# A change to a kernel

A Trainium2 kernel in raw Bass. Each change is traced through the code before it is run; then its result is given, and at the end why.

## The inputs

From the reference program:

~~~python
D_MODEL = 2048
BATCH = 1
SEQ = 256
DEPTH = 2
N_MIXERS = 2
N_META = 16
BLOCK = 128
WINDOW = 128
A_HEAD_DIM = 64
A_Q_HEADS = D_MODEL // A_HEAD_DIM
A_KV_HEADS = A_Q_HEADS // 8
A_GROUP = A_Q_HEADS // A_KV_HEADS
A_WIDTH = A_Q_HEADS * A_HEAD_DIM
A_KV_WIDTH = A_KV_HEADS * A_HEAD_DIM
A_IN = 2 * A_WIDTH + 2 * A_KV_WIDTH
B_HEAD_DIM = 128
B_HEADS = D_MODEL // B_HEAD_DIM
B_WIDTH = B_HEADS * B_HEAD_DIM
B_IN = 4 * B_WIDTH
B_PAD = BLOCK - N_META
N_BUCKETS = 32
MAX_DISTANCE = 128
N_A_LAYERS = (DEPTH + 1) // 2
N_B_LAYERS = DEPTH // 2
DEEPNORM_ALPHA = (2.0 * DEPTH) ** 0.25
DEEPNORM_BETA = (8.0 * DEPTH) ** -0.25
LN_EPS = 1e-5
NEG = -1e30
kernel_name = "hybrid_swa_sink_stickbreak_deepnorm"
_drawn_inputs = setup_inputs
def setup_inputs(seed: int = 0) -> dict:
    key = jax.random.key(seed)
    ks = jax.random.split(key, 10)
    f32 = jnp.float32
    nrm = jax.random.normal
    x = nrm(ks[0], (BATCH, SEQ, D_MODEL), f32)
    meta_tokens = nrm(ks[1], (N_META, D_MODEL), f32)
    rel_bias = 0.5 * nrm(ks[2], (N_BUCKETS, A_Q_HEADS), f32)
    w_in_a = nrm(ks[3], (N_A_LAYERS, D_MODEL, A_IN), f32) * D_MODEL ** -0.5
    sinks_a = 0.5 * nrm(ks[4], (N_A_LAYERS, A_Q_HEADS), f32)
    w_out_a = nrm(ks[5], (N_A_LAYERS, A_WIDTH, D_MODEL), f32) * (A_WIDTH ** -0.5 * DEEPNORM_BETA)
    w_in_b = nrm(ks[6], (N_B_LAYERS, D_MODEL, B_IN), f32) * D_MODEL ** -0.5
    w_out_b = nrm(ks[7], (N_B_LAYERS, B_WIDTH, D_MODEL), f32) * (B_WIDTH ** -0.5 * DEEPNORM_BETA)
    ln_g = 1.0 + 0.02 * nrm(ks[8], (DEPTH, D_MODEL), f32)
    ln_b = 0.02 * nrm(ks[9], (DEPTH, D_MODEL), f32)
    return {"x": x, "meta_tokens": meta_tokens, "rel_bias": rel_bias,
            "w_in_a": w_in_a, "sinks_a": sinks_a, "w_out_a": w_out_a,
            "w_in_b": w_in_b, "w_out_b": w_out_b, "ln_g": ln_g, "ln_b": ln_b}
def setup_inputs(seed=0):
    import zlib
    import numpy as np
    out = dict(_drawn_inputs(seed))
    spreads = {}
    factors = {'rel_bias': 3.276, 'sinks_a': 35.307}
    for name, (base, spread) in spreads.items():
        noise = np.random.default_rng([zlib.crc32(name.encode()), seed]).standard_normal(out[name].shape)
        drawn = base * np.exp(spread * noise) if base else spread * noise
        out[name] = __import__('jax').numpy.asarray(drawn.astype(out[name].dtype))
    for name, factor in factors.items():
        out[name] = (out[name] * factor).astype(out[name].dtype)
    return out
~~~

## The kernel

This version passes the check below. Parts that the changes do not touch are left out, as marked.

~~~python
import numpy as np
import concourse.bass as bass
from concourse import mybir
from contextlib import ExitStack
D = 2048
# ... lines 6 to 11 stand in the diff
CW = 256
ALPHA = (2.0 * 2) ** 0.25
EPS = 1e-5
NEG = -1e30
BIG = 3e38
A_HD = 64
A_SCALE = A_HD ** -0.5
B_SCALE = 128 ** -0.5
# ... lines 20 to 28 left out
B_KEYS = (slice(0, SEQ), slice(T + META, 2 * T))
B_ENDS = slice(T - 64, T + 64)
B_Q1, B_Q2 = BLK - META, SEQ - META
# ... lines 32 to 35 left out
P_OUT_A = P_Q0 + 2 * A_ITERS
P_B = P_OUT_A + D // CW
B_ITERS = 8
P_OUT_B = P_B + 4 * B_ITERS
# ... lines 40 to 46 left out
QUARTER = KT // 4
ROW_ITERS = D // RW
def trunk(nc, xT, chunks, rel_bias, sinks, onehot, tab_mask, consts, ln_cols, ln_rows, table, out):
    f32, f32r = mybir.dt.float32, mybir.dt.float32r
    ALU, ACT, AX = mybir.AluOpType, mybir.ActivationFunctionType, mybir.AxisListType
    with ExitStack() as ctx:
        def sb(name, shape, dt=f32):
            return ctx.enter_context(nc.sbuf_tensor(name, shape, dt))
        def sem(name):
            return ctx.enter_context(nc.semaphore(name))
        raw = sb("raw", [128, RAW_SLOTS, HALF, CW])
# ... lines 58 to 66 stand in the diff
        ident_r = sb("ident_r", [128, 128], f32r)
        cap = sb("cap", [128, 256 + 2 * META])
        neg_upper_r = sb("neg_upper_r", [128, 128], f32r)
        neg_ones_r = sb("neg_ones_r", [128, 128], f32r)
        mean_w = sb("mean_w", [128, 128])
        ln_gb = sb("ln_gb", [128, 2, KT])
        parts_r = sb("parts_r", [128, 2, B_Z2], f32r)
# ... lines 74 to 76 left out
        k_hi_cur, k_lo_cur = og_hi[:, KT - 1, :], og_lo[:, KT - 1, :]
        small = sb("small", [128, 7, 12])
# ... lines 79 to 81 left out
        work = sb("work", [128, WORK])
# ... lines 83 to 95 left out
        a = carve([("q", (2, T)), ("gate", (2, T)), ("og", (T,)), ("kT", (2, T)), ("V", (2, 256)), ("VL", (256,)),
                   ("V_cur", (2, 128)), ("VL_cur", (128,)), ("bias", (4, SW)), ("t", (4, SW)),
# ... lines 98 to 103 left out
        ln = carve([("skip", (3400,)), ("shift", (T,)), ("pair", (T,)), ("c_sum", (T,)), ("sq_sum", (T,)), ("sq", (2, T)),
                    ("mu", (T,)), ("m2", (T,)), ("var", (T,)), ("rstd", (T,)), ("tmp", (T,))])
        b = carve([("q", (2, SEQ)), ("kT", (2 * T,)), ("vT", (2 * T,)), ("V", (2, 256)), ("V_last", (128,)),
                   ("w", (B_Z2,)), ("sp", (B_Z2,)), ("gate", (2, SEQ)), ("og", (SEQ,))])
# ... lines 108 to 111 left out
        fold = small.rearrange("p a b -> p (a b)")[:, 8:16].rearrange("p (a b) -> p a b", b=2)
        bank = [ctx.enter_context(nc.psum_tensor(f"bank{n}", [128, 512], f32)) for n in range(8)]
        acc = bank[0:2]
        scores = bank[2:4]
        pt_bank, tab_bank, o_a = bank[4:6], bank[6], bank[7]
        z_bank, o_b, v_turned = bank[2:4], bank[5].rearrange("p (a b) -> p a b", b=SEQ), bank[6]
        row_acc = [bank[2 * j:2 * j + 2] for j in range(ROW_ITERS)]
        last_acc = (bank[7], bank[4])
        k_acc_0 = bank[5:7]
        v_acc = bank[2:4]
        mean_rows, sq_rows = bank[2][:, 0:T], bank[3][:, 0:T]
        B_SLOTS = (0, 2, 1, 3)
        def split_views(P, half, layer_b=False):
            at = 2 * half_slot(P) + half
            if layer_b or isinstance(P, int) and P >= P_B + 2:
                at = B_SLOTS[at]
            return w_hi[:, at, :, :], w_lo[:, at, :, :]
        def scores_at(i, c):
            if isinstance(i, int) and i == 0 and c >= 2:
# ... lines 131 to 133 left out
        raw_loaded = [sem(f"raw_loaded{s}") for s in range(RAW_SLOTS)]
        hi_ready, lo_ready, half_used = sem("hi_ready"), sem("lo_ready"), sem("half_used")
        tile_full = [sem("tile_full0"), sem("tile_full1")]
        tile_free = [sem("tile_free0"), sem("tile_free1")]
        x_loaded = [sem(f"x_loaded{n}") for n in range(8)]
        kv_loaded = [sem(f"kv_loaded{n}") for n in range(10)]
        kv_first, kv_hi, kv_lo = sem("kv_first"), sem("kv_hi"), sem("kv_lo")
        table_loaded, table_parts = sem("table_loaded"), sem("table_parts")
        consts_loaded, setup_loaded, consts_ready = sem("consts_loaded"), sem("setup_loaded"), sem("consts_ready")
        banks_cleared = sem("banks_cleared")
        x_hi_ready, x_lo_ready = sem("x_hi_ready"), sem("x_lo_ready")
        tab_psum, tab_ready, tab_stored, bias_loaded = (sem("tab_psum"), sem("tab_ready"), sem("tab_stored"),
                                                        sem("bias_loaded"))
        sink_ready, q_hi_ready, q_lo_ready = sem("sink_ready"), sem("q_hi_ready"), sem("q_lo_ready")
        vt_ready, v_copied, k_staged, v_staged = sem("vt_ready"), sem("v_copied"), sem("k_staged"), sem("v_staged")
        scores_ready, scores_read, max_ready, shift_step = (sem("scores_ready"), sem("scores_read"),
                                                            sem("max_ready"), sem("shift_step"))
        probs_exp, norm_step, probs_ready = sem("probs_exp"), sem("norm_step"), sem("probs_ready")
        pt_cleared, pt_ready, pt_copied, pv_done = sem("pt_cleared"), sem("pt_ready"), sem("pt_copied"), sem("pv_done")
        gate_exp, o_read, og_hi_ready, og_lo_ready = (sem("gate_exp"), sem("o_read"), sem("og_hi_ready"),
                                                      sem("og_lo_ready"))
        pair_sum, mean_ready, shift_ready = sem("pair_sum"), sem("mean_ready"), sem("shift_ready")
        c_ready, c_summed, sq_ready, sq_summed = sem("c_ready"), sem("c_summed"), sem("sq_ready"), sem("sq_summed")
        ln_step, normed, h_offset = sem("ln_step"), sem("normed"), sem("h_offset")
# ... lines 158 to 163 stand in the diff
        gateb_exp, gateb_den, rs_guess = sem("gateb_exp"), sem("gateb_den"), sem("rs_guess")
        quarter_used = sem("quarter_used")
        ht_ready, r_ready, rows_loaded = sem("ht_ready"), sem("r_ready"), sem("rows_loaded")
        summed, fin_step, out_ready, stored = sem("summed"), sem("fin_step"), sem("out_ready"), sem("stored")
        row_gb_loaded, r_scaled, stats_ready = sem("row_gb_loaded"), sem("r_scaled"), sem("stats_ready")
        stats_turned, stats_copied, sums_ready, act_out = (sem("stats_turned"), sem("stats_copied"),
                                                           sem("sums_ready"), sem("act_out"))
        centred, last_full, last_rows = sem("centred"), sem("last_full"), sem("last_rows")
# ... lines 172 to 190 left out
        def _(sp):
            def load(n, slot):
                sp.dma_start(raw[:, slot, :, :].rearrange("p t c -> p (t c)"), chunks[n]) \
                  .then_inc(raw_loaded[slot], 16)
            for n, cut in enumerate(X_PARTS):
                if n >= X_EARLY:
                    sp.dma_start(h[:, slice(*cut), :], xT[:, slice(*cut), :]).then_inc(x_loaded[n], 16)
                for m in KV_ORDER[n]:
                    if m < len(KV_PARTS):
                        lo, hi = KV_PARTS[m]
                        src = chunks[lo // 4][:, (lo % 4) * 2 * CW:(lo % 4 + hi - lo) * 2 * CW]
                        dst = kv_raw[:, lo:hi, :, :].rearrange("p k s c -> p (k s c)")
                    else:
                        chunk, lo, hi = KV_1_PARTS[m - len(KV_PARTS)]
                        src, dst = chunks[chunk][:, lo * CW:hi * CW], \
                            kv_1_raw[chunk][:, lo:hi, :].rearrange("p k c -> p (k c)")
                    sp.dma_start(dst, src).then_inc(kv_loaded[m], 16)
            for s in range(RAW_SLOTS):
                sp.wait_ge(kv_lo, (4, 8)[s])
                load(2 * RAW_SLOTS + s, s)
            with sp.Fori(3, N_CHUNKS // RAW_SLOTS) as r:
                for s in range(RAW_SLOTS):
                    sp.wait_ge(lo_ready, RAW_SLOTS * (r - 1) + s - 3)
                    load(RAW_SLOTS * r + s, s)
            def store(j, c, ready, count):
                sp.wait_ge(ready, count)
# ... lines 217 to 224 left out
            sp.wait_ge(stored, 16 * 8)
        @block.tensor
        def _(pe):
            mm = nc.tensor.matmul
            def project(P, m_hi, m_lo, cols, x_from=None, between=None, token_major=False, late=None,
                        banks=None, free_at=None, early=None, layer_b=False, x_pairs=None):
                for half in range(2):
# ... lines 232 to 236 left out
                    for u, k in order:
# ... lines 238 to 242 left out
                        if kt == 0 and not banks:
                            pe.wait_ge(tile_free[u], P if free_at is None else free_at)
                        if x_pairs and u == 0 and kt % 2 == 0:
                            pe.wait_ge(x_lo_ready, x_pairs + kt // 2 + 1)
# ... lines 247 to 262 left out
                        if kt == KT - 1:
                            last.then_inc(tile_full[u], 1)
# ... lines 265 to 278 left out
            def x_arrived(kt):
                if kt in [lo for lo, _ in X_PARTS]:
                    pe.wait_ge(x_lo_ready, [lo for lo, _ in X_PARTS].index(kt) + 1)
            def term_by_term(k):
# ... lines 283 to 285 left out
                pe.wait_ge(x_hi_ready, part + 1)
# ... lines 287 to 292 left out
                pe.wait_ge(x_lo_ready, part + 1)
# ... lines 294 to 307 left out
            for k in range(HALF):
# ... lines 309 to 311 left out
                for u in range(2):
                    last = first_terms(2, u, k)
                    if k == HALF - 1:
                        last.then_inc(tile_full[u], 1)
            for u in range(2):
# ... lines 317 to 322 left out
                last.then_inc(tile_full[u], 1)
# ... lines 324 to 329 left out
            def values_a():
                pe.wait_ge(banks_cleared, 2)
                pe.wait_ge(consts_loaded, 16 * 3)
                for u in range(2):
                    turn_value_a(u)
            def turn_value_a(u):
                pe.wait_ge(tile_free[u], P_V + 1)
# ... lines 337 to 477 left out
            def statistics():
# ... lines 479 to 481 left out
                mm(sq_rows, mean_w[:], ln["sq_sum"], start=True, stop=True).then_inc(mean_ready, 1)
            def queries_and_keys_0():
# ... lines 484 to 486 left out
                pe.wait_ge(gb_lo, 1)
                for half in range(2):
                    for k in range(HALF):
# ... lines 490 to 498 left out
                        if k == 0:
                            pe.wait_ge(lo_ready, 2 * (P_B + 1) + half - 3)
                        if kt == 0:
                            tiles = [tiles[0], tiles[2], tiles[3], tiles[1]]
                        pe.wait_ge(x_lo_ready, X_A + kt + 1)
                        for n, (o, whi, wlo, xh, xl, u) in enumerate(tiles):
                            if kt == 0 and n % 3 == 0:
                                pe.wait_ge(tile_free[u], P_B)
# ... lines 507 to 509 left out
                            if kt == KT - 1:
                                last.then_inc(tile_full[u], 1)
# ... lines 512 to 535 left out
            def residual_rows():
                pe.wait_ge(h_offset, KT)
                pe.wait_ge(o_read, O_A + KT)
# ... lines 539 to 547 left out
                pe.wait_ge(og_lo_ready, O_A + KT)
# ... lines 549 to 562 left out
            for j in range(ROW_ITERS - 1):
                if j == 1:
                    pe.wait_ge(r_ready, 8)
                for c in range(4):
                    quarter_arrived(j, c)
                    for u in range(2):
                        if j == 0 and c == 0:
                            pe.wait_ge(tile_free[u], P_OUT_B)
                        last = row_quarter(row_acc[j][u], u, c, slice(0, RW))
                        if c == 3:
                            last.then_inc(tile_full[u], 1)
# ... lines 574 to 581 left out
            pe.wait_ge(tile_free[0], P_OUT_B + 3)
# ... lines 583 to 590 left out
            pe.wait_ge(tile_free[0], P_OUT_B + 3)
            pe.wait_ge(stats_ready, 2)
            nc.tensor.transpose(acc[0][0:2, 0:128], stats, ident[:]).then_inc(stats_turned, 1)
# ... lines 594 to 600 left out
        def wait_slot_free(eng, P, half):
            if isinstance(P, int) and (P, half) in FREE:
                eng.wait_ge(*FREE[P, half])
            else:
                eng.wait_ge(half_used if half == 0 else tile_full[1], P - 1)
        def step_done(eng, n):
            if n == HALF // 2 - 1:
                eng.wait_ge(half_used, P_B + 2)
            elif n == HALF - 1:
                eng.wait_ge(tile_full[1], P_B + 2)
# ... lines 611 to 613 left out
        def _(act):
# ... lines 615 to 618 left out
            def split_hi(P, half, layer_b=False):
                act.wait_ge(raw_loaded[half], 16 * (P - 1))
                wait_slot_free(act, P, half)
                A(split_views(P, half, layer_b)[0], raw[:, half, :, :], ACT.Copy).then_inc(hi_ready, 1)
            def evac(P, u, dst, cols, scale=1.0):
                act.wait_ge(tile_full[u], P + 1)
                src = v_acc if isinstance(P, int) and P == P_V else acc
                A(dst, src[u][:, cols], ACT.Copy, scale=scale).then_inc(tile_free[u], 1)
            def x_part(n):
                act.wait_ge(x_loaded[n], 16)
                cut = slice(*X_PARTS[n])
                A(x_hi[:, cut, :], h[:, cut, :], ACT.Copy).then_inc(x_hi_ready, 1)
            def guess_rstd(y, v, ready, at, done):
# ... lines 632 to 634 left out
                A(y, y, ACT.Exp, scale=-0.5).then_inc(rs_guess, 1)
            def kv_part_hi(n):
# ... lines 637 to 639 left out
                for r, h_part, _ in kv_views(n):
                    A(h_part, r, ACT.Copy).then_inc(kv_hi, 1)
# ... lines 642 to 645 left out
            split_hi(2, 0)
# ... lines 647 to 649 left out
            A(rel_hi, setup["rel"][0:32, :], ACT.Copy).then_inc(table_parts, 1)
            A(onehot_r, setup["onehot"][0:32, :], ACT.Copy).then_inc(table_parts, 1)
            split_hi(2, 1)
            for u in range(2):
                evac(P_V, u, a["gate"][:, u, :], slice(0, T))
            split_hi(3, 0)
            act.wait_ge(setup_loaded, 16 * 3)
            flat = setup["consts"].rearrange("p a b -> p (a b)")
# ... lines 658 to 665 stand in the diff
                  pt_bank[u][:, 0:256].rearrange("p (a b) -> p a b", b=128), ACT.Copy).then_inc(v_copied, 1)
                A(a["VL"][0:16, u * 128:(u + 1) * 128], pt_bank[u][0:16, 256:384], ACT.Copy).then_inc(v_copied, 1)
            split_hi(3, 1)
            def queries(P, i, us=range(2)):
                if not (isinstance(i, int) and i == 0):
                    act.wait_ge(q_lo_ready, i)
                for u in us:
                    evac(P, u, backwards(a["q"][:, u, :]), slice(0, T), A_SCALE)
            def queries_hi(i):
                act.wait_ge(tile_free[1], P_Q0 + 1 if isinstance(i, int) and i == 0 else P_Q0 + 2 * i)
                A(q_hi, a["q"], ACT.Copy).then_inc(q_hi_ready, 1)
            queries(P_Q0, 0)
            queries_hi(0)
            split_hi(4, 0)
            split_hi(4, 1)
            def exps(i, cs=range(4)):
                act.wait_ge(shift_step, 2 * (i + 1))
                for c in cs:
                    for s, (lo, n, rows) in enumerate(((0, 272, 128), (272, 144, 128), (416, 16, 16))):
                        col = 4 * s + c
                        t = a["t"][0:rows, c, lo:lo + n]
                        A(t, t, ACT.Exp, bias=neg_max[0:rows, col:col + 1],
# ... lines 688 to 690 left out
            def copies(i, pair):
                n = 2 * i + pair
                if not (isinstance(n, int) and n == 0):
                    act.wait_ge(pv_done, 2 * n)
                for b in range(2):
                    act.wait_ge(pt_ready, 2 * n + b + 1)
                    A(a["pt"][:, b, :], pt_bank[b][:, 0:SW], ACT.Copy).then_inc(pt_copied, 1)
            def gate_tanh(P, i):
                for u in range(2):
                    act.wait_ge(tile_full[u], P + 1)
                    if not (isinstance(i, int) and i == 0):
                        act.wait_ge(o_read, 2 * i)
                    A(a["gate"][:, u, :], acc[u][:, 0:T], ACT.Tanh, scale=0.5).then_inc(gate_exp, 1)
            def gated_hi(i, pair):
                act.wait_ge(o_read, 2 * i + pair + 1)
                A(og_hi[:, 2 * i + pair, :], a["og"], ACT.Copy).then_inc(og_hi_ready, 1)
# ... lines 707 to 713 left out
            def body_a(i, last):
                Pg = P_Q0 + 2 * i
                if isinstance(i, int) and i == 1:
                    copies(i - 1, 0)
                    split_hi(Pg + 2, 0)
                else:
                    split_hi(Pg + 2, 0)
# ... lines 721 to 725 left out
                split_hi(Pg + 2, 1)
                exps(i)
                if not last:
                    split_hi(Pg + 3, 0)
                if last:
                    gated_hi(i - 1, 1)
                    gate_tanh(Pg + 1, i)
                    split_hi(Pg + 3, 0)
                else:
                    queries(Pg + 1, i + 1)
                split_hi(Pg + 3, 1)
# ... lines 737 to 746 left out
            def square(t, u, ready, count):
                act.wait_ge(ready, count)
                if not (isinstance(t, int) and t + u < 2):
                    act.wait_ge(sq_summed, t + u - 1)
                A(ln["sq"][:, u, :], h[:, t + u, :], ACT.Square).then_inc(sq_ready, 1)
            split_hi(P_OUT_A + 2, 0)
            split_hi(P_OUT_A + 2, 1)
# ... lines 754 to 762 stand in the diff
                split_hi(P + 2, 0)
                for u in range(2):
# ... lines 765 to 770 stand in the diff
                act.wait_ge(normed, n + 1)
                for t in (2 * n, 2 * n + 1):
                    gain, bias = (ln_gb[:, m, t:t + 1] for m in range(2))
# ... lines 774 to 787 stand in the diff
                if u:
# ... lines 789 to 796 stand in the diff
                    split_hi(P + 2, 0, True)
                    for u in range(2):
                        evac(P, u, b["q"][:, u, :], slice(0, SEQ), B_SCALE)
                    split_hi(P + 2, 1, True)
                    split_hi(P + 3, 0, True)
                    for u in range(2):
                        act.wait_ge(tile_full[u], P + 2)
                        if u:
                            A(b["kT"][:, T:T + META], acc[u][:, SEQ:T], ACT.Copy)
                        A(b["kT"][:, B_KEYS[u]] if u else b["kT"][:, 0:T], acc[u][:, 0:SEQ if u else T], ACT.Copy) \
# ... lines 807 to 814 stand in the diff
                for n, (z, w) in enumerate(parts):
                    act.wait_ge(z_capped, 3 * i + 2 * n + 1)
                    A(w, z, ACT.Abs).then_inc(sp_abs, 1)
                for n, (z, w) in enumerate(parts):
                    act.wait_ge(sp_abs, 2 * i + n + 1)
                    A(w, w, ACT.Exp, scale=-1.0).then_inc(sp_exp, 1)
                for n, (z, w) in enumerate(parts):
                    act.wait_ge(sp_exp, 2 * i + n + 1)
                    A(w, w, ACT.Ln, bias=1.0).then_inc(sp_ln, 1)
                for u in range(2):
# ... lines 825 to 830 stand in the diff
                for n, (z, w) in enumerate(parts):
                    act.wait_ge(tail_ready, 2 * i + n + 1)
                    A(w, z, ACT.Exp).then_inc(pt_copied, 1)
                act.wait_ge(vtb_ready, 2 * i + 1)
                A(b["V"].rearrange("p a b -> p (a b)"), v_turned[:], ACT.Copy).then_inc(vb_copied, 1)
                act.wait_ge(vtb_ready, 2 * i + 2)
                A(b["V_last"], bank[5][:, 0:128], ACT.Copy).then_inc(vb_copied, 1)
                for u in range(2):
                    act.wait_ge(tile_full[u], P + 3 + 1)
                    A(b["gate"][:, u, :], acc[u][:, 0:SEQ], ACT.Exp, scale=-1.0).then_inc(gateb_exp, 1)
                split_hi(P + 5, 1, True)
                for u in range(2):
                    act.wait_ge(o_read, O_A + 2 * i + u + 1)
                    A(og_hi[:, 2 * i + u, 0:SEQ], b["og"], ACT.Copy).then_inc(og_hi_ready, 1)
# ... lines 845 to 847 left out
            act.wait_ge(og_lo_ready, O_A + KT)
            act.dma_start(f["gb"], ln_rows.to_broadcast([128, 2, D])).then_inc(rows_loaded, 16)
            for n in range(8):
                j, tg = n // 4, n % 4
                act.wait_ge(ht_ready, n + 1)
                A(f["r"][:, j, tg * 512:(tg + 1) * 512], bank[2 + n % 6][:], ACT.Copy, scale=ALPHA) \
                    .then_inc(r_ready, 1)
            act.dma_start(row_gb, ln_rows[0, :, 0:1024]).then_inc(row_gb_loaded, 16)
            for j in range(ROW_ITERS - 1):
                for c in range(4):
                    act.wait_ge(raw_loaded[c % 2], 16 * (P_OUT_B + 2 * j + c // 2 + 1))
                    act.wait_ge(*((quarter_used, 3 * j + c + 1) if c < 3 else (tile_full[1], P_OUT_B + j + 1)))
                    A(w_hi[:, B_SLOTS[c], :, :], raw[:, c % 2, :, :], ACT.Copy).then_inc(hi_ready, 1)
# ... lines 861 to 863 left out
            A(stats_row, acc[0][0:2, 0:128], ACT.Copy).then_inc(stats_copied, 1)
            act.wait_ge(fin_step, 10)
            for c in range(2):
                act.wait_ge(sums_ready, c + 1)
                A(f["r"][:, 1, c * 512:(c + 1) * 512], bank[2 + c][:], ACT.Identity, scale=bn_mv[:, 1, 2:3]) \
                    .then_inc(act_out, 1)
        @block.vector
        def _(dve):
            V = nc.vector
            def split_lo(P, half, layer_b=False):
                hi_part, lo_part = split_views(P, half, layer_b)
                dve.wait_ge(raw_loaded[half], 16 * (P - 1))
                dve.wait_ge(hi_ready, 2 * P + half - 3)
                V.tensor_tensor(lo_part, raw[:, half, :, :], hi_part.bitcast(f32), ALU.subtract) \
                 .then_inc(lo_ready, 1)
            def x_rest(n):
                cut = slice(*X_PARTS[n])
                dve.wait_ge(x_hi_ready, n + 1)
                V.tensor_tensor(x_lo[:, cut, :], h[:, cut, :], x_hi[:, cut, :].bitcast(f32), ALU.subtract) \
                 .then_inc(x_lo_ready, 1)
# ... lines 884 to 886 left out
            def kv_part_lo(n):
                dve.wait_ge(kv_loaded[n], 16)
                for m, (r, h_part, l_part) in enumerate(kv_views(n)):
                    dve.wait_ge(kv_hi, kv_step(n) + m)
                    V.tensor_tensor(l_part, r, h_part.bitcast(f32), ALU.subtract).then_inc(kv_lo, 1)
# ... lines 892 to 896 left out
            V.tensor_tensor(first_lo, first_raw, first_hi.bitcast(f32), ALU.subtract).then_inc(kv_lo, 1)
# ... lines 898 to 903 left out
            split_lo(2, 0)
            dve.wait_ge(table_parts, 1)
            V.tensor_tensor(rel_lo, setup["rel"][0:32, :], rel_hi.bitcast(f32), ALU.subtract).then_inc(table_parts, 1)
            split_lo(2, 1)
# ... lines 908 to 912 left out
                            ALU.add).then_inc(tab_ready, 1)
            V.tensor_scalar(neg_sink, setup["sink"], -1.0, None, ALU.mult).then_inc(sink_ready, 1)
            def queries_lo(i):
                dve.wait_ge(q_hi_ready, i + 1)
                V.tensor_tensor(q_lo, a["q"], q_hi.bitcast(f32), ALU.subtract).then_inc(q_lo_ready, 1)
            split_lo(3, 0)
# ... lines 919 to 927 stand in the diff
            def row_maxima(i):
                dve.wait_ge(bias_loaded, 80 * (i + 1))
                for c in range(4):
                    if c % 2 == 0 and not (isinstance(i, int) and i == 0):
                        dve.wait_ge(pt_ready, 4 * i - 2 + c)
                    dve.wait_ge(scores_ready, 4 * i + c + 1)
                    V.tensor_tensor(a["t"][:, c, 0:416], scores_at(i, c)[:, 0:416], a["bias"][:, c, 0:416],
                                    ALU.add).then_inc(scores_read, 1)
                    V.tensor_tensor(a["t"][0:16, c, 416:432], scores_at(i, c)[0:16, 416:432],
                                    a["bias"][0:16, c, 416:432], ALU.add).then_inc(scores_read, 1)
                dve.wait_ge(scores_read, 8 * (i + 1))
                if not (isinstance(i, int) and i == 0):
# ... lines 940 to 945 left out
                V.scalar_tensor_tensor(neg_max, row_max, -1.0, sink, ALU.mult, ALU.min).then_inc(shift_step, 1)
                dve.wait_ge(shift_step, 2 * i + 1)
                V.tensor_tensor(sink_shift, neg_max, sink, ALU.subtract).then_inc(shift_step, 1)
            def normalise(i):
# ... lines 950 to 954 left out
                for c in range(4):
                    for s, (lo, n, rows) in enumerate(BLOCKS):
                        col = 4 * s + c
                        t = a["t"][0:rows, c, lo:lo + n]
                        V.tensor_scalar(t, t, rinv[0:rows, col:col + 1], None, ALU.mult).then_inc(probs_ready, 1)
            def gates(P, i):
                for u in range(2):
                    dve.wait_ge(gate_exp, 2 * i + u + 1)
                    g = a["gate"][:, u, :]
                    V.scalar_tensor_tensor(g, g, 1.0, acc[u][:, 0:T], ALU.add, ALU.mult).then_inc(tile_free[u], 1)
            def gated(P, i, pair):
                dve.wait_ge(pv_done, 4 * i + 2 * pair + 2)
                dve.wait_ge(tile_free[pair], P + 1)
                if pair or not (isinstance(i, int) and i == 0):
                    dve.wait_ge(og_lo_ready, 2 * i + pair)
                V.scalar_tensor_tensor(a["og"], backwards(o_a[:, 0:T]), 0.5, a["gate"][:, pair, :],
                                       ALU.mult, ALU.mult).then_inc(o_read, 1)
            def gated_lo(i, pair):
# ... lines 973 to 975 left out
                V.tensor_tensor(og_lo[:, t, :], a["og"], og_hi[:, t, :].bitcast(f32),
                                ALU.subtract).then_inc(og_lo_ready, 1)
# ... lines 978 to 986 left out
            def body_a(i, last):
# ... lines 988 to 996 left out
                split_lo(Pg + 2, 1)
# ... lines 998 to 1003 left out
                split_lo(Pg + 3, 0)
                split_lo(Pg + 3, 1)
# ... lines 1006 to 1014 left out
            def residual(P, u, t):
                dve.wait_ge(tile_full[u], P + 1)
                V.scalar_tensor_tensor(h[:, t, :], h[:, t, :], ALPHA, acc[u][:, 0:T], ALU.mult, ALU.add) \
                 .then_inc(tile_free[u], 1)
                dve.wait_ge(tile_free[u], P + 1)
            def shifted(t):
                V.tensor_tensor(h[:, t, :], h[:, t, :], ln["shift"], ALU.subtract).then_inc(c_ready, 1)
                dve.wait_ge(c_ready, t + 1)
                V.tensor_tensor(ln["c_sum"], ln["c_sum"], h[:, t, :], ALU.add).then_inc(c_summed, 1)
                dve.wait_ge(c_summed, t + 1)
            def squared(t, u):
                dve.wait_ge(sq_ready, t + 1)
                V.tensor_tensor(ln["sq_sum"], ln["sq_sum"], ln["sq"][:, u, :], ALU.add).then_inc(sq_summed, 1)
                dve.wait_ge(sq_summed, t + 1)
            def prepared(t):
                V.scalar_tensor_tensor(h[:, t, :], h[:, t, :], ALPHA, ln["shift"], ALU.mult, ALU.subtract) \
                 .then_inc(prepared_rows, 1)
            def combined(P, u, t):
                dve.wait_ge(tile_full[u], P + 1)
                dve.wait_ge(prepared_rows, t - 1)
# ... lines 1035 to 1046 stand in the diff
                    if P < P_B - 1:
                        prepared(t + 2 + u)
                for u in range(2):
# ... lines 1050 to 1057 stand in the diff
            for u in range(2):
                residual(P_OUT_A, u, u)
            V.tensor_tensor(ln["pair"], h[:, 0, :], h[:, 1, :], ALU.add).then_inc(pair_sum, 1)
            split_lo(P_OUT_A + 2, 0)
            split_lo(P_OUT_A + 2, 1)
            dve.wait_ge(shift_ready, 1)
            for u in range(2):
                shifted(u)
            for u in range(2):
# ... lines 1067 to 1072 stand in the diff
            def newton(y, v, tmp, step, at):
                V.tensor_tensor(tmp, v, y, ALU.mult).then_inc(step, 1)
                dve.wait_ge(step, at + 1)
                V.scalar_tensor_tensor(tmp, tmp, -0.5, y, ALU.mult, ALU.mult).then_inc(step, 1)
                dve.wait_ge(step, at + 2)
                V.scalar_tensor_tensor(y, tmp, 1.5, y, ALU.add, ALU.mult).then_inc(step, 1)
# ... lines 1079 to 1089 stand in the diff
            def on_pair(row):
                return row.rearrange("p (a t) -> p a t", a=1).to_broadcast([128, 2, T])
            def centre(n):
                hh = h[:, 2 * n:2 * n + 2, :]
                V.tensor_tensor(hh, hh, on_pair(ln["mu"]), ALU.subtract).then_inc(rows_centred, 1)
            def scaled(n):
                hh = h[:, 2 * n:2 * n + 2, :]
                dve.wait_ge(rows_centred, n + 1)
                V.tensor_tensor(hh, hh, on_pair(ln["rstd"]), ALU.mult).then_inc(normed, 1)
            def rest(n):
                pair = slice(2 * n, 2 * n + 2)
                step_done(dve, n)
                dve.wait_ge(x_hi_ready, X_A + KT + 2 * n + 2)
# ... lines 1103 to 1142 stand in the diff
                    V.tensor_tensor(z, z, cap[:, 0:256].rearrange("p (a b) -> p a b", b=128), ALU.min) \
# ... lines 1144 to 1150 stand in the diff
                for n, (z, w, s) in enumerate(parts):
                    dve.wait_ge(sp_ln, 2 * i + n + 1)
                    V.scalar_tensor_tensor(s, z, 0.0, w, ALU.max, ALU.add).then_inc(sp_ready, 1)
                for u in range(2):
                    dve.wait_ge(sp_hi_ready, 2 * i + u + 1)
                    V.tensor_tensor(sp_lo[:, B_HEADS[u]], b["sp"][:, B_HEADS[u]], sp_hi[:, B_HEADS[u]].bitcast(f32),
                                    ALU.subtract).then_inc(sp_lo_ready, 1)
                v_acc = v_acc_0 if isinstance(i, int) else acc
                for u in range(2):
                    dve.wait_ge(tile_full[u], P + 3)
                    if u:
# ... lines 1162 to 1169 stand in the diff
                    dve.wait_ge(gateb_exp, 2 * i + u + 1)
                    V.tensor_scalar(b["gate"][:, u, :], b["gate"][:, u, :], 1.0, None, ALU.add) \
                     .then_inc(gateb_den, 1)
                    dve.wait_ge(gateb_den, 4 * i + 2 * u + 1)
                    V.reciprocal(b["gate"][:, u, :], b["gate"][:, u, :]).then_inc(gateb_den, 1)
                    dve.wait_ge(gateb_den, 4 * i + 2 * u + 2)
                    V.tensor_tensor(b["gate"][:, u, :], acc[u][:, 0:SEQ], b["gate"][:, u, :], ALU.mult) \
                     .then_inc(tile_free[u], 1)
                split_lo(P + 5, 1, True)
                for u in range(2):
                    dve.wait_ge(pv_done, PV_A + 2 * i + u + 1)
                    dve.wait_ge(tile_free[u], P + 4)
                    dve.wait_ge(og_lo_ready, O_A + 2 * i + u)
                    V.tensor_tensor(b["og"], o_b[:, u, :], b["gate"][:, u, :], ALU.mult).then_inc(o_read, 1)
                    dve.wait_ge(o_read, O_A + 2 * i + u + 1)
                    dve.wait_ge(og_hi_ready, O_A + 2 * i + u + 1)
                    V.tensor_tensor(og_lo[:, 2 * i + u, 0:SEQ], b["og"], og_hi[:, 2 * i + u, 0:SEQ].bitcast(f32),
                                    ALU.subtract).then_inc(og_lo_ready, 1)
# ... lines 1188 to 1191 left out
            def out_cols(u, j):
                r = f["r"][:, u, RW * j:RW * (j + 1)]
                dve.wait_ge(tile_full[u], P_OUT_B + j + 1)
                V.tensor_tensor(r, row_acc[j][u][:], r, ALU.add).then_inc(tile_free[u], 1)
                dve.wait_ge(tile_free[u], P_OUT_B + j + 1)
                V.bn_stats(bn_out[:, u, j, :], r).then_inc(summed, 1)
            for j in range(ROW_ITERS - 1):
                P = P_OUT_B + 2 * (j + 1)
                split_lo(P, 0)
                split_lo(P, 1)
                split_lo(P + 1, 0)
                for u in range(2):
                    out_cols(u, j)
                split_lo(P + 1, 1)
            def last_cols(u):
                groups = ((row_acc[ROW_ITERS - 1][0], RW),) if u == 0 else ((last_acc[0], CW), (last_acc[1], CW))
                for n, (o, width) in enumerate(groups):
                    r = f["r"][:, u, D - RW + CW * n:D - RW + CW * n + width]
                    dve.wait_ge(last_full, u + n + 1)
                    V.tensor_tensor(r, o[:, 0:width], r, ALU.add).then_inc(last_rows, 1)
# ... lines 1212 to 1223 left out
            def normalise_tokens(u, cs):
                def step(c, second):
                    cut = slice(c * 512, (c + 1) * 512)
                    r = f["r"][:, u, cut]
                    if not second:
                        V.scalar_tensor_tensor(r, r, bn_mv[:, u, 0:1], f["gb"][:, 0, cut],
                                               ALU.subtract, ALU.mult).then_inc(centred, 1)
                    else:
                        dve.wait_ge(centred, 4 * u + c - cs[0] + 1)
                        V.scalar_tensor_tensor(r, r, bn_mv[:, u, 2:3], f["gb"][:, 1, cut],
                                               ALU.mult, ALU.add).then_inc(out_ready, 1)
# ... lines 1235 to 1244 left out
            for c in range(2):
                V.tensor_tensor(scaled_r[:, c * 512:(c + 1) * 512], f["r"][:, 1, c * 512:(c + 1) * 512],
                                f["gb"][:, 0, c * 512:(c + 1) * 512], ALU.mult).then_inc(r_scaled, 1)
            last_cols(1)
            token_rstd(1)
            V.tensor_scalar(stats[:, 0:1], bn_mv[:, 1, 0:1], -1.0, None, ALU.mult).then_inc(stats_ready, 1)
            token_newton(1)
            V.tensor_tensor(stats[:, 1:2], bn_mv[:, 1, 1:2], bn_mv[:, 1, 2:3], ALU.mult).then_inc(stats_ready, 1)
            normalise_tokens(1, range(2, 4))
        @block.gpsimd
        def _(pool):
# ... lines 1256 to 1261 left out
            pool.dma_start(ident[:], consts[:, 0, :]).then_inc(consts_loaded, 16)
            pool.dma_start(mean_w[:], consts[:, 6, :]).then_inc(consts_loaded, 16)
            pool.dma_start(ln_gb[:], ln_cols).then_inc(consts_loaded, 16)
# ... lines 1265 to 1267 left out
            def stage_keys(i, first):
                ax = i // 4
                if first:
                    pool.wait_ge(tile_free[0], P_K + 1)
                    pool.wait_ge(tile_free[1], P_K + 1)
# ... lines 1273 to 1278 left out
                def hankel(dst, at, rows, cols):
                    src = bass.AP(table, 4 * i * TAB + at, [[1, rows], [TAB, 4], [1, cols]])
                    pool.dma_start(dst, src).then_inc(bias_loaded, 16)
# ... lines 1282 to 1384 left out
~~~

## The check

Each version is built for the chip and then run in the instruction-level simulator with its race detector on. The run must end, and the outputs must be finite and agree with the reference within bounds. A version can fail by a data race, a semaphore race, a deadlock, NaN or inf, wrong values, a read of memory that it has not written, or a refusal by the build. The simulator fills memory that was never written with NaN and refuses most reads of bytes that still belong to an earlier tile.

## Change 1, to the kernel above

~~~diff
--- before.py
+++ after.py
@@ -6,6 +6,7 @@
 META = 16
 SEQ = 256
 T = META + SEQ
+XW = T + 2
 BLK = 128
 KT = D // 128
 HALF = KT // 2
@@ -58,9 +59,10 @@
         w_hi = sb("w_hi", [128, SPLIT_SLOTS, HALF, CW], f32r)
         w_lo = sb("w_lo", [128, SPLIT_SLOTS, HALF, CW], f32r)
         h = sb("h", [128, KT, T])
-        x_hi_all = sb("x_hi", [128, KT, T + 2], f32r)
-        x_lo_all = sb("x_lo", [128, KT, T + 2], f32r)
-        x_hi, x_lo = x_hi_all[:, :, 0:T], x_lo_all[:, :, 0:T]
+        x_hi_all = sb("x_hi", [128, KT, XW], f32r)
+        x_lo_all = sb("x_lo", [128, KT, XW], f32r)
+        x_hi, x_lo = (x.rearrange("p a b -> p (a b)")[:, 0:KT * T].rearrange("p (a b) -> p a b", b=T)
+                      for x in (x_hi_all, x_lo_all))
         og_hi = sb("og_hi", [128, KT, T], f32r)
         og_lo = sb("og_lo", [128, KT, T], f32r)
         ident = sb("ident", [128, 128])
@@ -158,6 +160,7 @@
         prepared_rows, rstd_ready, rows_centred = sem("prepared_rows"), sem("rstd_ready"), sem("rows_centred")
         x_used, mu_copied, gb_hi, gb_lo = sem("x_used"), sem("mu_copied"), sem("gb_hi"), sem("gb_lo")
         folded, folds_scaled = sem("folded"), sem("folds_scaled")
+        unfolded = sem("unfolded")
         z_ready, z_capped, sp_abs, sp_exp, sp_ln = sem("z_ready"), sem("z_capped"), sem("sp_abs"), sem("sp_exp"), sem("sp_ln")
         sp_ready, sp_hi_ready, sp_lo_ready = sem("sp_ready"), sem("sp_hi_ready"), sem("sp_lo_ready")
         tail_ready, vtb_ready, vb_copied = sem("tail_ready"), sem("vtb_ready"), sem("vb_copied")
@@ -658,8 +661,6 @@
             for dst, lo, n in ((ident_r, 0, 128), (cap, 128, 256 + 2 * META), (neg_upper_r, 512, 128),
                                (neg_ones_r, 640, 128)):
                 A(dst[:], flat[:, lo:lo + n], ACT.Copy).then_inc(consts_ready, 1)
-            act.wait_ge(consts_loaded, 16 * 3)
-            A(x_hi_all[:, :, T:T + 2], ln_gb.rearrange("p a k -> p k a"), ACT.Copy).then_inc(gb_hi, 1)
             for u in range(2):
                 act.wait_ge(vt_ready, u + 1)
                 A(a["V"][:, :, u * 128:(u + 1) * 128],
@@ -754,9 +755,11 @@
             act.wait_ge(mean_ready, 1)
             A(ln["shift"], bank[2][:, 0:T], ACT.Copy, scale=float(D // CW)).then_inc(shift_ready, 1)
             def scaled_hi(t):
-                A(x_hi[:, t, :], h[:, t, :], ACT.Identity, scale=ln_gb[:, 0, t:t + 1]).then_inc(x_hi_ready, 1)
+                A(x_hi_all[:, t, 0:T], h[:, t, :], ACT.Identity, scale=ln_gb[:, 0, t:t + 1]).then_inc(x_hi_ready, 1)
             for u in range(2):
                 square(0, u, c_ready, u + 1)
+                if u == 0:
+                    A(x_hi_all[:, :, T:T + 2], ln_gb.rearrange("p a k -> p k a"), ACT.Copy).then_inc(gb_hi, 1)
                 scaled_hi(u)
             for n in range(7):
                 P = P_OUT_A + 1 + n
@@ -765,6 +768,8 @@
                     square(2 + 2 * n, u, tile_free[u], P + 1)
                     scaled_hi(2 + 2 * n + u)
                 split_hi(P + 2, 1)
+            act.wait_ge(mean_ready, 2)
+            A(ln["m2"], mean_rows, ACT.Square).then_inc(ln_step, 1)
             guess_rstd(ln["rstd"], ln["var"], ln_step, 4, 0)
             def normal(n):
                 step_done(act, n)
@@ -774,14 +779,20 @@
                     A(x_hi[:, t, :], h[:, t, :], ACT.Identity, bias=bias, scale=gain).then_inc(x_hi_ready, 1)
                     act.wait_ge(x_hi_ready, X_A + KT + t + 1)
                     A(h[:, t, :], h[:, t, :], ACT.Identity, bias=bias, scale=gain).then_inc(h_offset, 1)
+            def folds(n, o, width, scale):
+                act.wait_ge(tile_full[n % 2], P_B + 1 + n // 2)
+                A(fold[:, n, 0:1], o[:, width:width + 1], ACT.Copy).then_inc(folded, 1)
+                A(fold[:, n, 1:2], o[:, width + 1:width + 2], ACT.Copy, scale=scale).then_inc(folded, 1)
             for n in range(6):
                 normal(n)
                 if n in (2, 4):
                     split_hi(P_B + 2, (n - 2) // 2)
+            for n in range(4):
+                folds(n, (acc + k_acc_0)[n], (SEQ, T)[n // 2], (B_SCALE, 1.0)[n // 2])
+            normal(6)
             for u in range(2):
                 act.wait_ge(folds_scaled, u + 1)
-                A(b["q"][:, u, :], b["w"][:, u * SEQ:(u + 1) * SEQ], ACT.Identity, bias=fold[:, u, 1:2], scale=-1.0) \
-                    .then_inc(tile_free[u], 1)
+                A(b["q"][:, u, :], b["w"][:, u * SEQ:(u + 1) * SEQ], ACT.Identity, bias=fold[:, u, 1:2], scale=-B_SCALE)                     .then_inc(tile_free[u], 1)
             for u in range(2):
                 act.wait_ge(folds_scaled, u + 3)
                 k, bias = b["sp"][:, u * T:(u + 1) * T], fold[:, 2 + u, 1:2]
@@ -789,8 +800,7 @@
                     A(b["kT"][:, T:T + META], k[:, SEQ:T], ACT.Identity, bias=bias, scale=-1.0)
                 A(b["kT"][:, B_KEYS[u]] if u else b["kT"][:, 0:T], k[:, 0:SEQ if u else T], ACT.Identity, bias=bias,
                   scale=-1.0).then_inc(tile_free[u], 1)
-            for n in (6, 7):
-                normal(n)
+            normal(7)
             def body_b(i):
                 P = P_B + 4 * i
                 if not isinstance(i, int):
@@ -807,8 +817,8 @@
                             .then_inc(tile_free[u], 1)
                 if isinstance(i, int):
                     split_hi(P + 3, 0, True)
-                split_hi(P + 3, 1, True)
-                if not isinstance(i, int):
+                else:
+                    split_hi(P + 3, 1, True)
                     split_hi(P + 4, 0, True)
                 parts = [(z_bank[u][:, 0:c.stop - c.start], b["w"][:, c]) for u, c in enumerate(B_HEADS)]
                 act.wait_ge(pv_done, PV_A + 2 * i)
@@ -825,6 +835,7 @@
                     act.wait_ge(sp_ready, 2 * i + u + 1)
                     A(sp_hi[:, B_HEADS[u]], b["sp"][:, B_HEADS[u]], ACT.Copy).then_inc(sp_hi_ready, 1)
                 if isinstance(i, int):
+                    split_hi(P + 3, 1, True)
                     split_hi(P + 4, 0, True)
                 split_hi(P + 4, 1, True)
                 split_hi(P + 5, 0, True)
@@ -919,9 +930,6 @@
             split_lo(3, 1)
             queries_lo(0)
             split_lo(4, 0)
-            dve.wait_ge(gb_hi, 1)
-            V.tensor_tensor(x_lo_all[:, :, T:T + 2], ln_gb.rearrange("p a k -> p k a"),
-                            x_hi_all[:, :, T:T + 2].bitcast(f32), ALU.subtract).then_inc(gb_lo, 1)
             dve.wait_ge(sink_ready, 2)
             dve.wait_ge(consts_ready, 4)
             BLOCKS = ((0, 272, 128), (272, 144, 128), (416, 16, 16))
@@ -1035,12 +1043,15 @@
                 V.tensor_tensor(h[:, t, :], h[:, t, :], acc[u][:, 0:T], ALU.add).then_inc(tile_free[u], 1)
             def scaled_rest(t):
                 dve.wait_ge(x_hi_ready, X_A + t + 1)
-                V.scalar_tensor_tensor(x_lo[:, t, :], h[:, t, :], ln_gb[:, 0, t:t + 1], x_hi[:, t, :].bitcast(f32),
-                                       ALU.mult, ALU.subtract).then_inc(x_lo_ready, 1)
+                V.scalar_tensor_tensor(x_lo_all[:, t, 0:T], h[:, t, :], ln_gb[:, 0, t:t + 1],
+                                       x_hi_all[:, t, 0:T].bitcast(f32), ALU.mult, ALU.subtract).then_inc(x_lo_ready, 1)
             def out_a(P, t):
-                split_lo(P + 2, 0)
+                if P >= P_B - 3:
+                    split_lo(P + 2, 0)
                 for u in range(2):
                     combined(P, u, t + u)
+                    if u == 0 and P < P_B - 3:
+                        split_lo(P + 2, 0)
                     dve.wait_ge(tile_free[u], P + 1)
                     V.tensor_tensor(ln["c_sum"], ln["c_sum"], h[:, t + u, :], ALU.add).then_inc(c_summed, 1)
                     dve.wait_ge(c_summed, t + u + 1)
@@ -1050,8 +1061,9 @@
                     squared(t + u, u)
                 if P < P_B - 1:
                     split_lo(P + 2, 1)
-                for u in range(2):
-                    scaled_rest(t + u)
+                scaled_rest(t)
+                if P < P_B - 1:
+                    scaled_rest(t + 1)
             V.memset(ln["c_sum"], 0.0).then_inc(ln_step, 1)
             V.memset(ln["sq_sum"], 0.0).then_inc(ln_step, 1)
             dve.wait_ge(ln_step, 2)
@@ -1067,6 +1079,10 @@
                 prepared(2 + u)
             for u in range(2):
                 squared(u, u)
+                if u == 0:
+                    dve.wait_ge(gb_hi, 1)
+                    V.tensor_tensor(x_lo_all[:, :, T:T + 2], ln_gb.rearrange("p a k -> p k a"),
+                                    x_hi_all[:, :, T:T + 2].bitcast(f32), ALU.subtract).then_inc(gb_lo, 1)
                 scaled_rest(u)
             for n in range(7):
                 out_a(P_OUT_A + 1 + n, 2 + 2 * n)
@@ -1079,11 +1095,10 @@
                 dve.wait_ge(step, at + 3)
             dve.wait_ge(mean_ready, 2)
             V.tensor_copy(ln["mu"], mean_rows).then_inc(mu_copied, 1)
-            dve.wait_ge(mu_copied, 1)
-            V.tensor_tensor(ln["m2"], ln["mu"], ln["mu"], ALU.mult).then_inc(ln_step, 1)
             dve.wait_ge(ln_step, 3)
             V.scalar_tensor_tensor(ln["var"], sq_rows, EPS, ln["m2"], ALU.add, ALU.subtract).then_inc(ln_step, 1)
-            split_lo(P_B + 1, 1)
+            scaled_rest(KT - 1)
+            dve.wait_ge(mu_copied, 1)
             dve.wait_ge(ln_step, 4)
             dve.wait_ge(rs_guess, 2)
             newton(ln["rstd"], ln["var"], ln["tmp"], ln_step, 4)
@@ -1103,40 +1118,43 @@
                 dve.wait_ge(h_offset, 2 * n + 2)
                 V.tensor_tensor(x_lo[:, pair, :], h[:, pair, :], x_hi[:, pair, :].bitcast(f32), ALU.subtract) \
                  .then_inc(x_lo_ready, 1)
-            def unfold(n, o, width, dst, scale):
-                u = n % 2
-                dve.wait_ge(tile_full[u], P_B + 1 + n // 2)
-                V.tensor_copy(fold[:, n, 0:1], o[:, width:width + 1]).then_inc(folded, 1)
-                V.tensor_scalar(fold[:, n, 1:2], o[:, width + 1:width + 2], scale, None, ALU.mult).then_inc(folded, 1)
-                dve.wait_ge(folded, 3 * n + 2)
+            def unfold(n, o, width, dst):
+                dve.wait_ge(folded, 2 * n + 2)
                 V.scalar_tensor_tensor(dst, ln["mu"][:, T - width:T], fold[:, n, 0:1], o[:, 0:width], ALU.mult,
-                                       ALU.subtract).then_inc(folded, 1)
-                dve.wait_ge(folded, 3 * n + 3)
-                V.scalar_tensor_tensor(dst, dst, scale, ln["rstd"][:, T - width:T], ALU.mult, ALU.mult) \
-                 .then_inc(folds_scaled, 1)
-            centre(0)
-            for n in range(KT // 2):
-                if n == 6:
-                    for m in range(2):
-                        unfold(m, acc[m], SEQ, b["w"][:, m * SEQ:(m + 1) * SEQ], B_SCALE)
-                    for m in range(2):
-                        unfold(2 + m, k_acc_0[m], T, b["sp"][:, m * T:(m + 1) * T], 1.0)
-                    split_lo(P_B + 2, 1)
+                                       ALU.subtract).then_inc(unfolded, 1)
+                dve.wait_ge(unfolded, n + 1)
+                V.tensor_tensor(dst, dst, ln["rstd"][:, T - width:T], ALU.mult).then_inc(folds_scaled, 1)
+            def both_rows(n):
+                centre(n)
                 scaled(n)
-                if n + 1 < KT // 2:
-                    centre(n + 1)
-                if n:
-                    rest(n - 1)
-                if n == 3:
-                    split_lo(P_B + 2, 0)
-            rest(KT // 2 - 1)
+            both_rows(0)
+            split_lo(P_B + 1, 1)
+            both_rows(1)
+            both_rows(2)
+            rest(0)
+            both_rows(3)
+            rest(1)
+            both_rows(4)
+            rest(2)
+            split_lo(P_B + 2, 0)
+            both_rows(5)
+            rest(3)
+            both_rows(6)
+            for m in range(2):
+                unfold(m, acc[m], SEQ, b["w"][:, m * SEQ:(m + 1) * SEQ])
+            for m in range(2):
+                unfold(2 + m, k_acc_0[m], T, b["sp"][:, m * T:(m + 1) * T])
+            both_rows(7)
+            split_lo(P_B + 2, 1)
+            for n in range(4, KT // 2):
+                rest(n)
             def body_b(i):
                 P = P_B + 4 * i
                 if not isinstance(i, int):
                     split_lo(P + 2, 0, True)
                     split_lo(P + 2, 1, True)
-                split_lo(P + 3, 0, True)
-                split_lo(P + 3, 1, True)
+                    split_lo(P + 3, 0, True)
+                    split_lo(P + 3, 1, True)
                 for u in range(2):
                     dve.wait_ge(z_ready, 2 * i + u + 1)
                     z = both(z_bank[u][:, 0:128], B_K1)
@@ -1144,7 +1162,9 @@
                      .then_inc(z_capped, 1)
                 z = z_bank[1][:, B_K2:B_K2 + B_L]
                 V.tensor_tensor(z, z, cap[:, 256:256 + B_L], ALU.min).then_inc(z_capped, 1)
-                if not isinstance(i, int):
+                if isinstance(i, int):
+                    split_lo(P + 3, 0, True)
+                else:
                     split_lo(P + 4, 0, True)
                 parts = [(z_bank[u][:, 0:c.stop - c.start], b["w"][:, c], b["sp"][:, c]) for u, c in enumerate(B_HEADS)]
                 dve.wait_ge(pt_copied, PT_A + 2 * i)
@@ -1162,8 +1182,9 @@
                         V.tensor_copy(b["vT"][:, T:T + META], v_acc[u][:, SEQ:T])
                     V.tensor_copy(b["vT"][:, B_KEYS[u]] if u else b["vT"][:, 0:T], v_acc[u][:, 0:SEQ if u else T]) \
                         .then_inc(tile_free[u], 1)
-                    if u == 0 and isinstance(i, int):
-                        split_lo(P + 4, 0, True)
+                if isinstance(i, int):
+                    split_lo(P + 3, 1, True)
+                    split_lo(P + 4, 0, True)
                 split_lo(P + 4, 1, True)
                 split_lo(P + 5, 0, True)
                 for u in range(2):
~~~

### Trace

1. Hunks in order.
   - `XW = T + 2` is added.
   - `x_hi`/`x_lo` become packed views (row pitch T=272) over the same tensors, whose own rows have pitch 274.
   - Semaphore `unfolded` is added.
   - The early ACT write of the gain/bias columns, with its `consts_loaded` wait, moves to after `square(0, 0, ...)`. The DVE counterpart moves to after `squared(0, 0)`.
   - `scaled_hi`/`scaled_rest` address `x_hi_all`/`x_lo_all`.
   - ACT computes `ln["m2"]` from `mean_rows` (bank 2).
   - The fold copies move to ACT (`folds`), and B_SCALE moves into the q activation.
   - `normal(6)` moves ahead of the q/k writes.
   - In `body_b`, `split_hi`/`split_lo` of P+3 and P+4 move for integer i.
   - `out_a` moves one split and postpones `scaled_rest(15)`.
   - The DVE centring loop is written out as `both_rows`.

2. Does packing let a write land on bytes still to be read? Packed row t covers words 272t to 272t+271; pitched row t covers 274t to 274t+273. Row 0 coincides. Packed row 7 covers 1904–2175, over pitched rows 6 (1644–1917) and 7 (1918–2191). Packed row 15 covers 4080–4351, over pitched rows 14 (3836–4109) and 15. So a packed row touches only pitched rows t-1 and t. In `normal(n)` and `rest(n)` the writes are preceded by `step_done(..., n)`. n=3 waits `half_used >= P_B + 2`, after half 0 (rows 0–7); n=7 waits `tile_full[1] >= P_B + 2`, after all rows. The remaining n fall in lines left out; `x_used` exists for that. Since a packed row reaches only backwards, a wait that covered pitched row t also covers t-1, because PE walks kt upwards and the Trainium skill's TensorE page has matmuls complete in program order.

3. Do the gain/bias columns destroy layer A's x? Column T of pitched row 0 is word 272, which is packed row 1. The ACT write follows `act.wait_ge(c_ready, 1)`; `shifted(0)` follows `residual`, which waits `tile_full[u] >= P_OUT_A + 1`, after every layer-A projection on PE that reads `x_hi` or `x_lo`. The DVE half follows `gb_hi`. Pitched columns 0:T and T:T+2 are disjoint, so the `scaled_hi` order is immaterial. PE reads after `pe.wait_ge(gb_lo, 1)`.

4. Who now orders ACT's reads of `ln_gb` after its DMA, with `act.wait_ge(consts_loaded, 16 * 3)` gone? `values_a` has `pe.wait_ge(consts_loaded, 16 * 3)` before turning values, and ACT waits `vt_ready`. That chain closes it; DVE inherits it through `gb_hi`.

5. `ln_step`: two memsets give 2, and DVE waits 2. ACT's m2 gives 3, DVE's var 4, Newton 5 to 7. DVE waits 3 before var, and ACT's `guess_rstd` waits 4. Each value can come from only one increment. `mu_copied` is waited before Newton, hence before `centre` reads mu.

6. Bank 2 after `mean_ready` 2: ACT runs `A(ln["m2"], mean_rows, ACT.Square)` while DVE runs `V.tensor_copy(ln["mu"], mean_rows)`. Both wait on the same value and neither waits on the other. These are two reads, so the data cannot differ through ordering. The Trainium skill's PSUM page, however, counts a ScalarE read with a VectorE read in one bank and quadrant as a collision on silicon. Whether this check's detector counts reads against reads is not shown. This stays open as a possible B. The var read uses bank 3, and comes after ACT's m2.

7. Does postponing `scaled_rest(15)` past `mean_ready` 2 deadlock with PE? PE needs `x_lo_ready` X_A+16 for kt=15. If `statistics()` came after that, PE and DVE would wait on each other. The call order is left out, but the old code already put `split_lo(P_B + 1, 1)` after the same `mean_ready` wait, and PE's half 1 starts with a wait on `lo_ready` for it. Row 15 is in half 1, so statistics precedes it. The new place of `split_lo(P_B + 1, 1)`, after `both_rows(0)`, needs only ACT's `rs_guess`, which needs m2 and var. No cycle.

8. `out_a` with P < P_B-3: `combined(P, 0, t)` waits `tile_full[0] >= P + 1`, whose weights were split in earlier trips. Lo splits stay in order: (P+2,0), (P+2,1). For the last trip they are (P_B+1,0), then (P_B+1,1), (P_B+2,0), (P_B+2,1).

9. The ACT/DVE cycle in the written-out sequence. `both_rows` waits only on DVE. `rest(0)` needs `normal(0)` (normed 1, present); `rest(2)` needs normed 3; `split_lo(P_B + 2, 0)` needs ACT's split after `normal(2)`. `rest(3)` needs `normal(3)`. ACT's `folds` come after `normal(5)`, normed 6, which `both_rows(5)` gives before `rest(3)`. `normal(6)` needs normed 7, given before `unfold`. `folds_scaled` comes from unfold; `normal(7)` needs 8. Each is met.

10. Fold arithmetic. Old q = -(mu·f0 - o)·scale·rstd + scale·f1. New: dst = (mu·f0 - o)·rstd, activation scale -B_SCALE, bias B_SCALE·f1. Equal. Keys use 1.0 and -1.0 as before. `folded` reaches 2n+2 after tile n's two copies, and DVE waits that before reading the same bank, while ACT has moved on to another bank (0, 1, 5, 6). The ACT bias read of `fold` follows `folds_scaled`, which follows `folded`.

11. `body_b(0)`: DVE now waits `z_ready` 1 and 2 before `split_lo(P+3, 0)`, and `tile_full` P+3 before `(P+3, 1)`. ACT's `split_hi(P+3, 1)` follows `sp_ready`. That is safe if PE issues scores and the value projection (P+2) before the gate projection (P+3). PE's body is left out. What is visible agrees: the value copies wait `tile_full` P+3, gates P+3+1, and the tail and turned values come ahead of the gate on ACT. Lo order (P+3,0), (P+3,1), (P+4,0), (P+4,1), (P+5,0) matches the hi order on ACT.

12. Readers of `x_hi_all` in `queries_and_keys_0` are unseen; they need columns T and T+1 for the folds, so pitched addressing is what they must use. `project` takes packed rows from `x_hi`, gated by `x_pairs`.

13. Weighing: no certain fault was found. The residual risks are the two unordered reads of bank 2 (B) and the unseen PE order in `body_b(0)` (D). The riskiest new access is `normal`'s packed write over pitched rows, closed by `step_done` and the backwards-only overlap. The forecast is a pass, with B as the chief alternative.

Verdict before the run: it passes the check (chance of passing: 66 in 100).

### Result

The version failed with a data race.

~~~text
PsumBankConflict: PSUM bank conflict (core 0): Activation READ(bank2) and the earlier DVE READ(bank2) both use PSUM bank 2, partitions 0-31, and nothing orders them: the earlier instruction is DVE instruction #444 and engine Activation is only synchronized with DVE instructions through #442.
Prior Instruction I-5227 : DVE TensorCopy wait:S[mean_ready]>=2 out=[dt.float32@work_set+5032:[[8192, 128], [1, 272]]] in=[dt.float32@bank2_set:[[512, 128], [1, 272]]]  update:S[mu_copied]++1
Current Instruction I-4169 : ACT Activation wait:S[mean_ready]>=2 out=[dt.float32@work_set+5304:[[8192, 128], [1, 272]]] in=[dt.float32@bank2_set:[[512, 128], [1, 272]], 0, 1, 0] func=ActivationFunctionType.Square  update:S[ln_step]++1
~~~

## Trying a fix

Step 6 found it: DVE #444 (`mu_copied`) and ACT I-4169 (`ln_step`) both read bank 2 on `mean_ready` 2, and ACT knows DVE only through #442. The moved `ln["m2"]` line set it off. ACT should wait for `mu_copied` and square the SBUF copy, leaving bank 2 to DVE.

~~~diff
--- before.py
+++ after.py
@@ -769,6 +769,6 @@
                     scaled_hi(2 + 2 * n + u)
                 split_hi(P + 2, 1)
-            act.wait_ge(mean_ready, 2)
-            A(ln["m2"], mean_rows, ACT.Square).then_inc(ln_step, 1)
+            act.wait_ge(mu_copied, 1)
+            A(ln["m2"], ln["mu"], ACT.Square).then_inc(ln_step, 1)
             guess_rstd(ln["rstd"], ln["var"], ln_step, 4, 0)
             def normal(n):
~~~

ACT no longer touches bank 2 there, so no later PE write needs ordering after it either. DVE raises `mu_copied` before it waits for `ln_step` 3, so no cycle arises, and the counts 3 to 7 stay as they were. `ln["mu"]` holds the same values as `mean_rows`. The remaining risk is a second fault behind this one: the packed rows over pitched ones, or the unprinted PE order in `body_b(0)`. Chance of passing: 80 in 100.

The patched version passed the check.

The patched version passes, which confirms that the shared read of bank 2 was the fault that failed the run; it was not run on a chip. The patch cures it: ACT no longer reads `mean_rows`, and still computes `ln["m2"]`. Given up is the overlap of ACT's square with DVE's copy. Waiting for `mu_copied` but still squaring `mean_rows` would also order the two reads. No hunk of change 1 was tested alone.

## Why change 1 failed

The rule that decides is in the Trainium skill's PSUM page: two engines may not touch one bank and quadrant at the same time, reads against reads included. The check enforces it by asking for an order between them.

Before change 1, DVE alone read `mean_rows` at this point. It copied the row, waited for `mu_copied` and squared `ln["mu"]` from SBUF.

A chip would be harmed whenever the two reads overlap, which a common release makes likely (not run). The page measured a ScalarE read with a VectorE read raising `PSUM_COLLISION` on 20 of 20 executes, with colliding readers mostly getting wrong data.

The trace in hindsight. Step 6 found the exact pair, wrote "neither waits on the other", and then left it "open as a possible B", on the ground that "Whether this check's detector counts reads against reads is not shown". The check's text indeed does not say, but the rule that step 6 itself cites pointed to a fault. With both waits at `mean_ready` 2 and no edge between the two reads, the missing order did not depend on timing, so step 13's "no certain fault was found" and the pass forecast were wrong. Step 6's remark that "the data cannot differ through ordering" also misleads: in a collision the page reports wrong data for readers.

Step 1 says that the early ACT write moves "with its `consts_loaded` wait"; the diff drops that wait, as step 4 rightly has it. The deadlock risk kept from step 11 did not appear: the patched version has the same `body_b` lines and ended. The word ranges of step 2, the `ln_step` counts of step 5 and the signs of step 10 hold on recount.

To carry over. When a change moves a PSUM read to a second engine, list every other engine's access to that bank and quadrant, and find the wait, or the chain of waits, that orders it against the moved read. Two accesses released by the same semaphore value are the first to look at. Two reads of one PSUM bank and quadrant by different engines that nothing orders are already a conflict.
